# A change to a kernel

A Trainium2 kernel in raw Bass. Each change is traced through the code before it is run; then its result is given, and at the end why.

## The inputs

From the reference program:

~~~python
D_MODEL = 1024
BATCH = 1
SEQ = 512
DEPTH = 1
GRID_W = 64
HEAD_DIM = 64
N_HEADS_DIL = 8
N_HEADS_NA = 8
WIDTH_DIL = N_HEADS_DIL * HEAD_DIM
WIDTH_NA = N_HEADS_NA * HEAD_DIM
DIL_PATTERNS = ((128, 1), (512, 4), (2048, 16))
QUERY_BLOCK = 64
NA_ROWS_MAX = 8
NA_COLS = 16
T5_BUCKETS = 32
T5_MAX_DISTANCE = 1024
D_FF = 2816
CONV_WIDTH = 3
RMS_EPS = 1e-6
IN_SPLITS = (WIDTH_DIL, WIDTH_DIL, WIDTH_DIL, WIDTH_NA, WIDTH_NA, WIDTH_NA, D_MODEL, D_MODEL)
IN_COLS = sum(IN_SPLITS)
DEPTH_2 = 2
CTX_LEN = 256
N_BRANCH = 3
BRANCH_W = 1024
Q_BLOCK = 128
EPS = 1e-6
ROPE_BASE = 10000.0
NEG_INF = -1e30
MLA_HEADS = 8
MLA_NOPE = 64
MLA_ROPE = 32
MLA_V = 128
MLA_Q_RANK = 384
MLA_KV_RANK = 256
DIFF_HEADS = 8
DIFF_HD = 64
DIFF_V = 2 * DIFF_HD
SWA_HEADS = 16
SWA_KV_HEADS = 4
SWA_GROUP = SWA_HEADS // SWA_KV_HEADS
SWA_HD = 64
WINDOW = 128
D_IN = sum(IN_SPLITS_2)
_drawn_inputs = setup_inputs
def setup_inputs(seed=0):
    out = dict(first_inputs(seed))
    for name, value in second_inputs(seed + 1).items():
        if name != "x":
            out[name + "_2"] = value
    return out
def setup_inputs(seed=0):
    import zlib
    import numpy as np
    out = dict(_drawn_inputs(seed))
    spreads = {}
    factors = {'g_mix': 8.0,
     'g_ffn': 3.898,
     'conv_b': 8.0,
     'g_final': 2.714,
     'b_mod_2': 5.188,
     'norm_g_2': 5.635,
     'mla_q_norm_2': 8.0,
     'mla_kv_norm_2': 8.0,
     'diff_lq1_2': 2.911,
     'diff_lk1_2': 8.0,
     'diff_lk2_2': 6.283,
     'diff_subln_2': 8.0,
     'swa_sink_2': 8.0,
     'final_norm_2': 2.865}
    for name, (base, spread) in spreads.items():
        noise = np.random.default_rng([zlib.crc32(name.encode()), seed]).standard_normal(out[name].shape)
        drawn = base * np.exp(spread * noise) if base else spread * noise
        out[name] = __import__('jax').numpy.asarray(drawn.astype(out[name].dtype))
    for name, factor in factors.items():
        out[name] = (out[name] * factor).astype(out[name].dtype)
    return out
~~~

## The kernel

This version passes the check below. Parts that the changes do not touch are left out, as marked.

~~~python
import math
from itertools import islice
from contextlib import ExitStack
import numpy as np
import concourse.bass as bass
from concourse import mybir
F32 = mybir.dt.float32
F32R = mybir.dt.float32r
ACT = mybir.ActivationFunctionType
ALU = mybir.AluOpType
AXX = mybir.AxisListType.X
D = 1024
NK = D // 128
# ... lines 14 to 71 left out
class Stage:
    def __init__(self, kind, **kw):
        self.kind = kind
        self.p = kw
        self.base = {}
    def __getitem__(self, key):
        return self.p.get(key)
    def at(self, base):
        self.base = dict(base)
        return self
def plan():
    st = [Stage("setup"), Stage("mod"), Stage("norm", what="h1", nk=8, size=D, ctx=False)]
    units = dict(n=4, nh=3, subs=1, cq=False, first=True, unroll=1)
    st += [Stage("units", name="dil", nn=5, items=8, chunks=8, **units), Stage("units", name="na", nn=4, items=8, chunks=8, **units)]
    st += [Stage("merge", name="mix", subs=2, ctx=False), Stage("out", name="first", ctx=False)]
    st += [Stage("norm", what="h2", nk=8, size=D, ctx=False), Stage("up"), Stage("down")]
    st += [Stage("norm", what="gfinal", nk=8, size=D, ctx=False)]
    for l in range(2):
# ... lines 90 to 92 left out
        if cq:
            st += [Stage("ctxload")]
        st += [Stage("norm", what="layer", nk=8, size=D, ctx=True, l=l)]
        st += [Stage("pre", **com)]
        st += [Stage("norm", what="qn", nk=3, size=384, ctx=cq, l=l), Stage("norm", what="kvn", nk=2, size=256, ctx=True, l=l)]
        st += [Stage("units", name="mla", n=8, nh=1, nn=1, subs=1, items=ni, chunks=nc, unroll=2, **com)]
        st += [Stage("merge", name="merge", r=0, subs=1, ctx=cq, l=l)]
        st += [Stage("units", name="diff", n=8, nh=4, nn=0, subs=1, items=2 * ni, chunks=nc, unroll=1, **com)]
        st += [Stage("merge", name="merge", r=1, subs=1, ctx=cq, l=l)]
        st += [Stage("swapre", **com)]
        st += [Stage("units", name="swa", n=8, nh=2, nn=0, subs=2, items=ni, chunks=nc, unroll=1, **com)]
        st += [Stage("merge", name="merge", r=2, subs=1, ctx=cq, l=l)]
        if cq:
            st += [Stage("ctxload")]
        st += [Stage("out", name="layer", ctx=cq, l=l)]
    st += [Stage("norm", what="final", nk=8, size=D, ctx=False), Stage("store")]
# ... lines 109 to 112 left out
    keys = ("h n square square_mm rstd scaled high x_t mm_ev rope_in rope_mm roped q_mm k_mm kv_ev vt_in vt_mm v_ev z_ev tanh scores maxed exped normed "
            "pt_act pt_dve transposed o_done o_sq o_ss o_rs y bias merged up_ev gelu out_ev ctx_in").split()
# ... lines 115 to 117 left out
    for i, s in enumerate(st):
        s.base = dict(now)
# ... lines 120 to 125 left out
        elif k == "units":
            n, subs = s["n"], s["subs"]
            add(s, h=n * s["nh"], n=n * s["nn"], scores=n * subs * s["items"], maxed=n * subs * s["items"],
# ... lines 129 to 135 left out
            if s["name"] == "diff":
# ... lines 137 to 139 left out
        elif k == "merge":
            if s["subs"] == 2 or s["r"] == 2:
                s.p["h_end"] = now["h"] + 8 * s["subs"]
            add(s, h=8 * s["subs"], n=8 * s["subs"], tanh=8 * s["subs"], merged=8 * s["subs"])
        elif k == "out":
            add(s, n=8, out_ev=8)
        elif k == "up":
            s.p["h_end"] = now["h"] + 44
# ... lines 148 to 156 left out
    totals = dict(now)
    return st, totals
# ... lines 159 to 170 left out
def program(nc, w, out, scratch_t5, scratch_na):
    stages, totals = plan()
    ctx = ExitStack()
    with ctx:
        def sb(name, shape, dt=F32):
            return ctx.enter_context(nc.sbuf_tensor(name, shape, dt))
# ... lines 177 to 184 left out
        WRAW = sb("w_raw", [128, 2, NK, 128])
        WR = sb("w_high", [128, 2, NK, 128], F32R)
        WL = sb("w_low", [128, 2, NK, 128], F32R)
# ... lines 188 to 193 left out
        PP = sb("probs", [128, 5120])
# ... lines 195 to 236 left out
        def sem(name):
            return ctx.enter_context(nc.semaphore(name))
        S = {k: sem("s_" + k) for k in totals if k not in ("h", "n")}
        s_raw = [sem("s_raw0"), sem("s_raw1")]
        s_plain = [sem("s_plain0"), sem("s_plain1")]
        s_high = sem("s_whigh")
        s_low = sem("s_wlow")
        s_h = sem("s_split_done")
# ... lines 245 to 268 left out
        def cnt(s, key, t, per, off):
            return t * per + (s.base[key] + off)
        def slot(s, ring, off):
            return (s.base[ring] + off) % 2
        def half(s, ring, t, per, off):
            assert per % 2 == 0 or isinstance(t, int)
            if isinstance(t, int):
                return (t * per + s.base[ring] + off) // 2
            return t * (per // 2) + (s.base[ring] + off) // 2
        def load_split(sp, s, t, per, off, parts):
            if not isinstance(t, int) or s.base["h"] + t * per + off >= 2:
                sp.wait_ge(s_low, cnt(s, "h", t, per, off - 1))
            k = slot(s, "h", off) if not isinstance(t, int) else (s.base["h"] + t * per + off) % 2
            for dst, src in parts:
                sp.dma_start(WRAW[:, k, dst[0], dst[1]], src).then_inc(s_raw[k], 16)
        def cols(wv, c0, n=128, at=0):
            return [((slice(4 * a, 4 * a + 4), slice(at, at + n)), wv[:, 4 * a:4 * a + 4, bass.ds(c0, n)]) for a in (1, 0)]
        def load_plain(sp, s, t, per, off, parts):
            if not isinstance(t, int) or s.base["n"] + t * per + off >= 2:
                sp.wait_ge(s_n, cnt(s, "n", t, per, off - 1))
            k = slot(s, "n", off) if not isinstance(t, int) else (s.base["n"] + t * per + off) % 2
# ... lines 290 to 339 left out
        def sp_stage(sp, s):
# ... lines 341 to 345 left out
            elif k == "units":
                n, nh = s["n"], s["nh"]
# ... lines 348 to 370 left out
                elif name == "diff":
# ... lines 372 to 382 left out
            elif k == "merge":
                if s["subs"] == 2:
                    def body(t, u, i):
                        for j in range(2):
                            if not (isinstance(i, int) and i + j == 0):
# ... lines 388 to 397 left out
            elif k == "out":
                wv = wo1 if l is None else wo2[l]
# ... lines 400 to 418 left out
                    load_split(sp, s, 0, 0, g, [((slice(0, 8), slice(64 * a, 64 * a + 64)), src) for a in range(2)])
                for j in range(2):
                    load_split(sp, s, 0, 0, 4 + j, cols(win2[l], C_SV + 128 * j))
        def raw_slot(s, t, per, off):
            return (s.base["h"] + t * per + off) % 2 if isinstance(t, int) else slot(s, "h", off)
        def act_high(act, s, t, per, off):
            k = raw_slot(s, t, per, off)
            g = s.base["h"] + off + (t * per if isinstance(t, int) else 2)
            if s["h_end"] is not None and isinstance(t, int) and g >= s["h_end"]:
                return
            act.wait_ge(s_raw[k], half(s, "h", t, per, off) * 32 + 32)
# ... lines 430 to 442 stand in the diff
            k = raw_slot(s, t, per, off)
            pe.wait_ge(s_low, cnt(s, "h", t, per, off + 1))
            last = None
            for lo, n, ps in groups:
                for kc in range(NK):
                    trio = [(WR[:, k, kc, 0:m], HR[:, kc, lo:lo + n]), (WR[:, k, kc, 0:m], HL[:, kc, lo:lo + n]),
                            (WL[:, k, kc, 0:m], HR[:, kc, lo:lo + n])]
                    for j, (a, b) in enumerate(trio):
                        last = mm(ps, a, b, start=kc == 0 and j == 0, stop=kc == NK - 1 and j == 2)
                    if kc < NK - 1 or lo != groups[-1][0]:
                        yield
            last.then_inc(s_h, 1)
            yield
        def pe_split(*a, **kw):
            for _ in split_steps(*a, **kw):
                pass
        def few(steps, n):
            for _ in range(n):
# ... lines 461 to 470 left out
        def mod_block(*a):
            for _ in mod_steps(*a):
                pass
        def plain_slot(s, t, per, off):
            return (s.base["n"] + t * per + off) % 2 if isinstance(t, int) else slot(s, "n", off)
# ... lines 476 to 486 left out
        def items_of(s, i, sub):
# ... lines 488 to 498 left out
            maps = 2 if name == "diff" else 1
            for qt in range(4):
                for m in range(maps):
                    if name == "mla":
                        r, kk = slice(0, 96), KB[0:96, 0, :]
                    elif name == "diff":
                        r = slice(64 * m, 64 * m + 64)
                        kk = KB[r, 0, :]
                    else:
                        r = slice(64 * sub, 64 * sub + 64)
# ... lines 509 to 524 left out
            if cq:
                for qt in range(2):
                    for m in range(maps):
                        if name == "mla":
                            r, kk = slice(0, 96), KB[0:96, 0, :]
                        elif name == "diff":
                            r = slice(64 * m, 64 * m + 64)
                            kk = KB[r, 0, :]
                        else:
                            r = slice(64 * sub, 64 * sub + 64)
# ... lines 535 to 540 left out
        def chunks_of(s, i, sub):
# ... lines 542 to 549 left out
            if name == "swa":
                r = slice(64 * sub, 64 * sub + 64)
# ... lines 552 to 575 left out
        def done_by(n, n_side, idx):
            return max(n_side - TAIL, 0) * idx // (n - 1)
        def pe_scores(pe, s, t, u, i, sub, side, n_side):
            ui, per = s["unroll"], s["unroll"] * s["subs"]
            pe.wait_ge(S["y"], cnt(s, "y", t, per, u * s["subs"] + sub))
            n = s["items"]
            for idx, it in enumerate(items_of(s, i, sub)):
                o = (u * s["subs"] + sub) * n + idx
                if idx >= 2:
                    pe.wait_ge(S["exped"], cnt(s, "exped", t, per * n, o - 1))
                b = 2048 + 1024 * (idx % 2)
# ... lines 587 to 595 left out
                if idx:
                    few(side, done_by(n, n_side, idx) - done_by(n, n_side, idx - 1))
            for _ in side:
                pass
        def act_exps(act, s, t, u, i, sub, splits):
            n, per = s["items"], s["unroll"] * s["subs"] * s["items"]
            for idx, it in enumerate(items_of(s, i, sub)):
                o = (u * s["subs"] + sub) * n + idx
                for at, args in splits:
                    if at == idx:
                        act_high(act, *args)
                act.wait_ge(S["maxed"], cnt(s, "maxed", t, per, o + 1))
                b = 2048 + 1024 * (idx % 2)
                src = it["dst"] if s["first"] else PS[:, b + it["lo"]:b + it["hi"]]
                if s["name"] == "swa":
# ... lines 611 to 617 stand in the diff
            def maxima(idx):
                it, o = its[idx], (u * s["subs"] + sub) * n + idx
                dve.wait_ge(S["scores"], cnt(s, "scores", t, per, o + 1))
                b = 2048 + 1024 * (idx % 2)
                src = PS[:, b + it["lo"]:b + it["hi"]]
                if s["first"]:
                    v.tensor_tensor_reduce(out=it["dst"], in0=src, in1=it["bias"], scale=1.0, scalar=-3.0e38, op0=ALU.add, op1=ALU.max,
                                           accum_out=MX[:, idx:idx + 1])
                    v.drain()
                    v.tensor_scalar(NM[:, idx:idx + 1], MX[:, idx:idx + 1], -1.0, None, ALU.mult).then_inc(S["maxed"], 1)
                elif s["name"] == "swa":
                    h = 2 * i + sub
                    v.tensor_reduce(MX[:, idx:idx + 1], src, AXX, ALU.max, negate=True)
                    v.drain()
                    v.tensor_tensor(NM[:, idx:idx + 1], MX[:, idx:idx + 1], NSK[:, s["l"], h:h + 1], ALU.min).then_inc(S["maxed"], 1)
                else:
                    v.tensor_reduce(NM[:, idx:idx + 1], src, AXX, ALU.max, negate=True).then_inc(S["maxed"], 1)
            def normalise(idx):
                it, o = its[idx], (u * s["subs"] + sub) * n + idx
                dve.wait_ge(S["exped"], cnt(s, "exped", t, per, o + 1))
                one = slice(idx, idx + 1)
                if s["name"] == "swa":
                    v.tensor_tensor(SL[:, one], SL[:, one], SE[:, one], ALU.add)
                    v.drain()
                v.reciprocal(RL[:, one], SL[:, one])
                v.drain()
                if it["map"] == 0:
                    v.tensor_scalar(it["dst"], it["dst"], RL[:, one], None, ALU.mult).then_inc(S["normed"], 1)
                else:
                    v.tensor_scalar(RL[:, one], RL[:, one], NLAM[:, s["l"]:s["l"] + 1], None, ALU.mult)
                    v.drain()
# ... lines 649 to 657 stand in the diff
            normalise(n - 1)
        def pe_values(pe, s, t, u, i, sub, beside=lambda: None, side=iter(()), first=0, n_side=1):
            n, per = s["chunks"], s["unroll"] * s["subs"]
            chs = chunks_of(s, i, sub)
            po = u * s["subs"] + sub
            def turn(c):
                for j, tile in enumerate(chs[c][0]):
                    b = 2048 + 1024 * (c % 2) + 128 * j
                    last = nc.tensor.transpose(PS[:, b:b + 128], tile, ident[:, :])
                last.then_inc(S["transposed"], 1)
            def product(c):
# ... lines 669 to 686 left out
        def evac_pt(eng, s, t, u, i, sub, which, after=None):
            n, per = s["chunks"], s["unroll"] * s["subs"]
            po = u * s["subs"] + sub
            chs = chunks_of(s, i, sub)
            for c in range(which, n, 2):
# ... lines 692 to 697 left out
                if after is not None:
# ... lines 699 to 704 left out
        SCALE = {"dil": 0.125, "na": 0.125, "mla": 96.0 ** -0.5, "diff": 0.125, "swa": 0.125}
        def qk_steps(pe, s, t, u, i, ahead):
# ... lines 707 to 728 left out
            else:
                yield from split_steps(pe, s, t, s["nh"], 0, 128, tgroups(0, cq))
                if ahead and name == "diff":
# ... lines 732 to 734 left out
                yield from split_steps(pe, s, t, s["nh"], 1, 128, tgroups(2, not s["first"]))
        def side_plan(s):
            q = {"mla": 3}.get(s["name"], 8) * (2 if s["cq"] else 1)
            k = {"mla": 4, "swa": 0}.get(s["name"], 8 if s["first"] else 16)
            at = min([idx for idx in range(s["items"]) if done_by(s["items"], q + k, idx) >= q] + [s["items"]])
            return q + k, at + 1
        def pe_rope(pe, s, t, u, name):
# ... lines 742 to 744 left out
            nr = 2 if name == "diff" else 1
# ... lines 746 to 751 left out
        def v_steps(pe, s, t, u, i):
# ... lines 753 to 759 left out
            pe.wait_ge(S["roped"], cnt(s, "roped", t, ui * (2 if name == "diff" else 1), (u + 1) * (2 if name == "diff" else 1)))
# ... lines 761 to 780 left out
        def pe_proj_z(pe, s, t, u, i):
# ... lines 782 to 787 left out
            elif name == "diff":
                pe_split(pe, s, t, 4, 3, 128, tgroups(2, s["cq"]))
        def act_proj_qk(act, s, t, u, i, first=False):
# ... lines 791 to 800 left out
            per = s["nh"]
# ... lines 802 to 810 left out
                act_high(act, s, t, per, 2)
            act.wait_ge(s_h, cnt(s, "h", t, per, 2))
            for d, p in evac_cols(s, 2, KB[:, 0, :], not s["first"]):
                last = act.activation(d, p, ACT.Copy)
            last.then_inc(S["rope_in"], 1)
        def dve_rope(dve, s, key_off, t, per, x, rows, b, cos, sin):
            dve.wait_ge(S["rope_mm"], cnt(s, "rope_mm", t, per, key_off + 1))
            v = nc.vector
            tmp = EB[0:rows, 0, 0:LAT]
            v.tensor_tensor(x, x, cos, ALU.mult)
            v.tensor_tensor(tmp, PS[0:rows, 512 * b:512 * b + 512], sin, ALU.mult)
# ... lines 822 to 837 stand in the diff
                dve_rope(dve, s, 2 * u, t, 2 * ui, Q[:, 0:LAT], 128, 0, TAB["cos_hd"][:, :], TAB["sin_hd"][:, :])
                dve_rope(dve, s, 2 * u + 1, t, 2 * ui, KB[:, 0, 0:LAT], 128, 2, TAB["cos_hd"][:, :], TAB["sin_hd"][:, :])
        def act_proj_v(act, s, t, u, i, first=False):
            if s["name"] in ("mla", "swa"):
                return
            if first:
                act_high(act, s, t, s["nh"], 3)
            act.wait_ge(s_h, cnt(s, "h", t, s["nh"], 3))
            for d, p in evac_cols(s, 0, v_features(s), not s["first"]):
                last = act.activation(d, p, ACT.Copy)
# ... lines 848 to 862 stand in the diff
        def z_off(s, u):
            return {"mla": (2, u), "diff": (4, 3), "swa": (2, 1)}[s["name"]]
        def act_proj_z(act, s, t, u, i):
            if s["first"]:
                return
            per, off = z_off(s, u)
            if s["name"] != "swa":
                act_high(act, s, t, per, off + 1)
            act.wait_ge(s_h, cnt(s, "h", t, per, off + 1))
            po = {"mla": u, "diff": u, "swa": 2 * u}[s["name"]]
            act.wait_ge(S["y"], cnt(s, "y", t, s["unroll"] * s["subs"], po))
            for d, p in evac_cols(s, 2, Z, s["cq"]):
                last = act.activation(d, p, ACT.Tanh, scale=0.5)
            last.then_inc(S["tanh"], 1)
        def dve_proj_z(dve, s, t, u, i):
# ... lines 878 to 885 stand in the diff
            last.then_inc(S["z_ev"], 1)
            nc.vector.drain()
        def dve_output(dve, s, t, u, i, sub):
            name, cq, per = s["name"], s["cq"], s["unroll"] * s["subs"]
            po = u * s["subs"] + sub
            v = nc.vector
            if name != "diff":
                dve.wait_ge(S["o_done"], cnt(s, "o_done", t, per, po + 1))
            if s["first"]:
                yk = i + (0 if name == "dil" else 4)
                v.tensor_copy(Y[:, yk, 0:LAT], bank(5)).then_inc(S["y"], 1)
                return
            r = slice(64 * sub, 64 * sub + 64) if name == "swa" else slice(0, 128)
            groups = [(0, LAT, 5)] + ([(LAT, CTX, 7)] if cq else [])
            if name == "diff":
# ... lines 901 to 908 left out
            for lo, n, b in groups:
                src = EB[:, 0, lo:lo + n] if name == "diff" else PS[r, 512 * b:512 * b + n]
                dst = Y[r, bass.ds(i, 1), lo:lo + n].rearrange("p a t -> p (a t)") if not isinstance(i, int) else Y[r, i, lo:lo + n]
# ... lines 912 to 940 left out
        def moved(s):
            m = Stage(s.kind, **s.p)
            m.base = dict(s.base)
            for key, per in (("h", s["nh"]), ("n", s["nn"]), ("v_ev", 1), ("vt_in", 1), ("vt_mm", 1), ("z_ev", 1), ("rope_in", 1), ("tanh", 1), ("kv_ev", 1),
                             ("roped", 2 if s["name"] == "diff" else 1), ("rope_mm", 2 if s["name"] == "diff" else 1), ("y", s["subs"])):
                m.base[key] += per
            return m
        def splits(s, nxt, t, u, sub):
            name = s["name"]
            if name == "mla":
                return []
            if name == "swa":
                return [(0, (s, t, 2, 2) if sub == 0 else (nxt, t, 2, 1))]
            return [(0, (nxt, t, s["nh"], 1)), (side_plan(s)[1], (nxt, t, s["nh"], 2))]
        def pe_units(pe, s):
            name = s["name"]
            nxt = moved(s)
            def prologue():
                for _ in qk_steps(pe, s, 0, 0, 0, False):
                    pass
                pe_rope(pe, s, 0, 0, name)
                for _ in v_steps(pe, s, 0, 0, 0):
# ... lines 963 to 979 left out
            def wait_q(t, u):
                if s["first"]:
                    pe.wait_ge(S["rope_in"], cnt(s, "rope_in", t, s["unroll"], u + 1))
                else:
                    m = 2 if name == "diff" else 1
                    pe.wait_ge(S["roped"], cnt(s, "roped", t, s["unroll"] * m, (u + 1) * m))
            def step(t, u, i):
                wait_q(t, u)
                if name == "swa":
                    pe_scores(pe, s, t, u, i, 0, swa_z(t, u, i), nz)
                    pe_values(pe, s, t, u, i, 0)
                    pe_scores(pe, s, t, u, i, 1, qk_steps(pe, nxt, t, u, i + 1, True), n_side)
                    pe_values(pe, s, t, u, i, 1, lambda: pe_rope(pe, nxt, t, u, name))
                    return
                pe_scores(pe, s, t, u, i, 0, qk_steps(pe, nxt, t, u, i + 1, True), n_side)
                for _ in late_mods(i, (0,)):
                    pass
                values = v_steps(pe, nxt, t, u, i + 1)
# ... lines 998 to 1000 left out
                else:
                    pe_values(pe, s, t, u, i, 0, lambda: pe_rope(pe, nxt, t, u, name), values, 3)
                for rest in (mods, values, late_mods(i, (3,))):
                    for _ in rest:
                        pass
                if name == "diff":
                    pe_oss(pe, s, t, u, i)
                pe_proj_z(pe, nxt, t, u, i + 1)
                pe_turn_v(pe, nxt, t, u)
                for _ in late_mods(i, (4,)):
                    pass
            def epilogue(t, u, i):
# ... lines 1013 to 1019 left out
                for _ in mods:
# ... lines 1021 to 1024 left out
                if name == "diff":
# ... lines 1026 to 1044 left out
        def act_units(act, s):
            name = s["name"]
            nxt = moved(s)
# ... lines 1048 to 1055 left out
            def step(t, u, i):
                act_exps(act, s, t, u, i, 0, splits(s, nxt, t, u, 0))
                if s["first"]:
                    load_bias(act, s, i + 1)
                if name == "swa":
                    evac_pt(act, s, t, u, i, 0, 0, lambda c: act_proj_z(act, s, t, u, i) if c == 0 else None)
                    act_exps(act, s, t, u, i, 1, splits(s, nxt, t, u, 1))
                    act_proj_qk(act, nxt, t, u, i + 1)
                    evac_pt(act, s, t, u, i, 1, 0)
                    return
                act_proj_qk(act, nxt, t, u, i + 1)
                evac_pt(act, s, t, u, i, 0, 0, lambda c: act_high(act, nxt, t, 4, 3) if name == "diff" and c == 2 else None)
                if name == "diff":
                    act_osq(act, s, t, u, i)
                act_proj_v(act, nxt, t, u, i + 1)
                act_proj_z(act, nxt, t, u, i + 1)
            def epilogue(t, u, i):
                act_exps(act, s, t, u, i, 0, splits(s, nxt, t, u, 0) if name == "swa" else [])
# ... lines 1074 to 1079 left out
                if name == "diff":
# ... lines 1081 to 1086 left out
            else:
                units(act, s, prologue, step, epilogue)
        def dve_bias(dve, s, i):
            if s["first"]:
                per = 16 if s["name"] == "dil" else 64
                dve.wait_ge(S["bias"], s.base["bias"] + per * (i + 1))
            if s["name"] == "na":
                for j in range(2):
                    bt = BT[:, j, :].rearrange("p (a c) -> p a c", c=64)
                    nc.vector.tensor_tensor(bt, bt, TAB["colmask"][:, :].unsqueeze(1).to_broadcast([128, 14, 64]), ALU.add)
                nc.vector.drain()
        def dve_units(dve, s):
# ... lines 1099 to 1120 stand in the diff
                evac_pt(dve, s, t, u, i, 0, 1, beside)
                dve_output(dve, s, t, u, i, 0)
                dve_proj_v(dve, nxt, t, u, i + 1)
# ... lines 1124 to 1136 stand in the diff
                prologue()
                for i in range(7):
                    step(i, 0, i)
                epilogue(7, 0, 7)
            else:
                units(dve, s, prologue, step, epilogue)
            if name == "na":
                dve.wait_ge(s_n, s.base["n"] + 16)
                modulation(nc.vector, 16, 48, bank(1, 64), V_BADA + 16)
                modulation(nc.vector, 48, 52, bank(1, 8, 64), V_BMOD)
                nc.vector.drain()
                norm_scale(nc.vector, 1, 32, 0, V_GFFN)
# ... lines 1149 to 1174 left out
        def act_norm(act, s):
            nk = s["nk"]
            if s["what"] in ("h1", "h2", "layer"):
                act_high(act, Stage("first", h_end=None).at(s.base), 0, 0, 0)
# ... lines 1179 to 1187 left out
            last.then_inc(S["rstd"], 1)
            if s["what"] in ("h1", "h2", "layer"):
                for kc in range(nk):
                    act.wait_ge(S["scaled"], s.base["scaled"] + kc + 1)
                    for x, lo, n, a, b in norm_source(s, kc):
                        last = act.activation(HR[:, kc, lo:lo + n], TU[:, kc % 2, lo:lo + n], ACT.Identity, bias=b)
                    last.then_inc(S["high"], 1)
        def dve_norm(dve, s):
            v = nc.vector
            dve.wait_ge(S["rstd"], s.base["rstd"] + 1)
            n0 = TOK if s["ctx"] else LAT
# ... lines 1199 to 1206 stand in the diff
                    v.scalar_tensor_tensor(out=HL[:, kc, lo:lo + n], in0=TU[:, kc % 2, lo:lo + n], scalar=b,
                                           in1=HR[:, kc, lo:lo + n].bitcast(F32), op0=ALU.add, op1=ALU.subtract)
                v.drain()
            for kc in range(s["nk"]):
                for x, lo, n, a, b in norm_source(s, kc):
                    dst = TU[:, kc % 2, lo:lo + n] if split else x
                    last = v.scalar_tensor_tensor(out=dst, in0=x, scalar=a, in1=RS[:, lo:lo + n], op0=ALU.mult, op1=ALU.mult)
                if split:
                    last.then_inc(S["scaled"], 1)
                    if kc:
                        low(kc - 1)
            if split:
                low(s["nk"] - 1)
        def pe_stage(pe, s):
# ... lines 1221 to 1249 left out
            elif k == "merge":
                subs = s["subs"]
                def body(t, u, i):
                    for j in range(subs):
                        off = u * subs + j
                        gb = j if subs == 2 else 0
                        if subs == 2:
                            if s.base["tanh"] + j > 0 or not isinstance(t, int):
# ... lines 1258 to 1262 left out
                        if s.base["merged"] + off > 0:
                            pe.wait_ge(S["merged"], cnt(s, "merged", t, 2, off))
# ... lines 1265 to 1275 left out
            elif k == "out":
                def body(t, u, i):
                    kk = pe_wait_plain(pe, s, t, 2, u)
                    if s.base["out_ev"] > 0 or not isinstance(t, int):
# ... lines 1280 to 1292 left out
            elif k == "up":
                def body(t, u, i):
                    for j in range(2):
                        if not (isinstance(i, int) and i < 2):
# ... lines 1297 to 1350 left out
        def act_stage(act, s):
# ... lines 1352 to 1357 left out
                act.activation(CS[:, 1, :, 1], VT[:, V_CC:V_CC + 8], ACT.Tanh, scale=0.5).then_inc(s_cs, 1)
                act.wait_ge(s_setup, 5)
                act.activation(LT[:, :], LT[:, :], ACT.Exp).then_inc(s_ref, 1)
            elif k == "norm":
                act_norm(act, s)
            elif k == "units":
                act_units(act, s)
            elif k == "merge":
                subs = s["subs"]
                def body(t, u, i):
                    for j in range(subs):
                        off = u * subs + j
                        act_high(act, s, t, 2, off + 1)
                        act.wait_ge(s_h, cnt(s, "h", t, 2, off + 1))
                        if s.base["merged"] + off >= 2 or not isinstance(t, int):
                            act.wait_ge(S["merged"], cnt(s, "merged", t, 2, off - 1))
                        for d, p in evac_cols(s, j if subs == 2 else 0, SQ[:, off % 2, :], s["ctx"]):
                            last = act.activation(d, p, ACT.Tanh, scale=0.5)
                        last.then_inc(S["tanh"], 1)
                if subs == 2:
                    body(0, 0, 0)
                    with act.Fori(1, 7) as t:
                        body(t, 0, t)
                    body(7, 0, 7)
                elif s["r"] == 2:
                    with act.Fori(0, 3) as t:
                        for u in range(2):
                            body(t, u, t * 2 + u)
                    for u in range(2):
# ... lines 1387 to 1415 left out
        def dve_stage(dve, s):
            k, l = s.kind, s["l"]
            v = nc.vector
            if k == "setup":
# ... lines 1420 to 1449 left out
                for ll in range(2):
                    li = 0.8 - 0.6 * math.exp(-0.3 * ll)
                    v.tensor_tensor(NLAM[:, ll:ll + 1], LT[:, 2 * ll + 1:2 * ll + 2], LT[:, 2 * ll:2 * ll + 1], ALU.subtract)
# ... lines 1453 to 1458 left out
            elif k == "mod":
                dve.wait_ge(s_mod, 4)
                modulation(v, 0, 16, PS[:, 0:32], V_BADA)
                v.drain()
                norm_scale(v, 0, 8, 0, V_GMIX)
            elif k == "norm":
                dve_norm(dve, s)
            elif k == "units":
                dve_units(dve, s)
            elif k == "merge":
                subs = s["subs"]
# ... lines 1470 to 1476 stand in the diff
                        groups = evac_cols(s, 2 + j if subs == 2 else 2, SQ[:, off % 2, :], s["ctx"])
                        for d, p in groups:
                            v.scalar_tensor_tensor(out=d, in0=d, scalar=1.0, in1=p, op0=ALU.add, op1=ALU.mult)
                        v.drain()
                        nn = TOK if s["ctx"] else LAT
                        dst = M[:, i, 0:nn] if isinstance(i, int) else M[:, bass.ds(i, 1), 0:nn].rearrange("p a t -> p (a t)")
                        if fresh:
                            v.tensor_scalar(dst, SQ[:, off % 2, 0:nn], 0.5, None, ALU.mult).then_inc(S["merged"], 1)
                        else:
                            v.scalar_tensor_tensor(out=dst, in0=SQ[:, off % 2, 0:nn], scalar=0.5, in1=dst, op0=ALU.mult, op1=ALU.add)\
                             .then_inc(S["merged"], 1)
# ... lines 1488 to 1501 left out
            elif k == "out":
                g0 = 16 if l is None else 64 + 24 * l
# ... lines 1504 to 1507 left out
                        big = XT if lo == 0 else CT
                        dst = big[:, bass.ds(i, 1), :].rearrange("p a t -> p (a t)")
                        gate = MOD[:, bass.ds(i + g0, 1), c]
                        last = v.scalar_tensor_tensor(out=dst, in0=ps, scalar=gate, in1=dst, op0=ALU.mult, op1=ALU.add)
                    last.then_inc(S["out_ev"], 1)
                repeat(dve, 8, 2, body)
            elif k == "up":
                def gated(t, u, i):
                    dve.wait_ge(S["gelu"], cnt(s, "gelu", t, 2, u + 1))
                    b = 1024 * (u % 2)
                    v.tensor_tensor(F[:, bass.ds(i, 1), :].rearrange("p a t -> p (a t)"), PP[:, b:b + 512], PP[:, b + 512:b + 1024], ALU.mult)
# ... lines 1519 to 1525 stand in the diff
                        c = i + NF * j
                        cw = [VT[:, bass.ds(c + b, 1)] for b in (V_CW0, V_CW1, V_CW2, V_CB)]
                        v.tensor_scalar(U, ps, cw[1], cw[3], ALU.mult, ALU.add)
                        v.drain()
                        v.scalar_tensor_tensor(out=U[:, 1:512], in0=ps[:, 0:511], scalar=cw[0], in1=U[:, 1:512], op0=ALU.mult, op1=ALU.add)
                        v.drain()
                        v.scalar_tensor_tensor(out=U[:, 0:511], in0=ps[:, 1:512], scalar=cw[2], in1=U[:, 0:511], op0=ALU.mult, op1=ALU.add)\
# ... lines 1533 to 1539 stand in the diff
                    for u in range(2):
                        body(t, u, t * 2 + u)
                for u in range(2):
                    body(NF // 2 - 1, u, NF - 2 + u)
                gated(NF // 2 - 1, 1, NF - 1)
                dve.wait_ge(s_n, s.base["n"] + 44)
                modulation(v, 52, 96, bank(7, 88), V_BMOD + 4)
                v.drain()
                for a, (m0, c, g) in enumerate(((56, 0, V_NG), (56, 1, V_NG), (80, 0, V_NG + 8), (80, 1, V_NG + 8))):
                    norm_scale(v, a + 2, m0, c, g)
            elif k == "down":
                for hf in range(2):
                    dve.wait_ge(s_n, s.base["n"] + 11 * (hf + 1))
                    for m in range(4):
                        kc = 4 * hf + m
                        v.scalar_tensor_tensor(out=XT[:, kc, :], in0=bank(kc), scalar=MOD[:, 40 + kc, 0:1], in1=XT[:, kc, :],
# ... lines 1556 to 1562 stand in the diff
                    for d, p in evac_cols(s, 2 * (j % 2), dst, s["cq"] or j >= 3, rows):
                        last = v.tensor_copy(d, p)
                    last.then_inc(S["mm_ev"], 1)
                v.drain()
                dve_rope(dve, s, 0, 0, 1, Q[0:96, 0:LAT], 96, 0, TAB["cos_mla"][:, :], TAB["sin_mla"][:, :])
# ... lines 1568 to 1574 stand in the diff
                        v.tensor_copy(KB[:, j, :], PS[:, 512 * b:512 * b + TOK]).then_inc(S["mm_ev"], 1)
                    else:
                        v.tensor_copy(PP[:, TOK * (j - 4):TOK * (j - 3)], PS[:, 512 * b:512 * b + TOK]).then_inc(S["mm_ev"], 1)
                v.drain()
                for g in range(4):
                    dve_rope(dve, s, g, 0, 1, KB[:, g, 0:LAT], 128, 4 + g, TAB["cos_hd"][:, :], TAB["sin_hd"][:, :])
                for e in range(2):
                    dve.wait_ge(S["vt_mm"], s.base["vt_mm"] + e + 1)
                    v.tensor_copy(VB[:, :, 128 * e:128 * e + 128], PS[:, 1024 * e:1024 * e + TOK].rearrange("p (a d) -> p a d", d=128))
            elif k == "ctxload":
                for j in range(4):
                    dve.wait_ge(S["x_t"], s.base["x_t"] + 8 + j + 1)
# ... lines 1587 to 1595 left out
        block = ctx.enter_context(nc.Block())
        @block.sync
        def _(sp):
            for s in stages:
                sp_stage(sp, s)
            o = out[0].rearrange("(a p) d -> p a d", p=128)
            for a in range(4):
                sp.wait_ge(s_out, 2 * a + 2)
                sp.dma_start(o[:, a, :], YM[:, 1024 * a:1024 * a + 1024]).then_inc(s_load, 16)
            sp.wait_ge(s_load, sum_loads + 64)
            sp.wait_ge(s_scr, 160)
        @block.tensor
        def _(pe):
            for s in stages:
                pe_stage(pe, s)
                fence(pe, s)
        @block.scalar
        def _(act):
# ... lines 1614 to 1619 stand in the diff
                dve_stage(dve, s)
                fence(dve, s)
INPUTS = ("x c w_ada b_ada g_mix w_in rel_bias na_rpb w_branch_dil w_branch_na w_out g_ffn w_up conv_w conv_b w_down g_final "
          "c_2 ctx_2 c_ctx_2 w_mod_2 b_mod_2 norm_g_2 w_in_2 mla_q_norm_2 mla_w_uq_2 mla_kv_norm_2 mla_w_ukv_2 diff_lq1_2 diff_lk1_2 "
          "diff_lq2_2 diff_lk2_2 diff_subln_2 swa_sink_2 w_branch_2 w_out_2 final_norm_2").split()
def kernel(**inputs):
    import numpy as _np
    import concourse.bacc as _bacc
    from concourse import mybir as _mybir
    from concourse.bass_utils import run_bass_kernel_spmd as _run
    nc = _bacc.Bacc("TRN2", target_bir_lowering=False, num_devices=1)
# ... lines 1631 to 1643 left out
~~~

## The check

Each version is built for the chip and then run in the instruction-level simulator with its race detector on. The run must end, and the outputs must be finite and agree with the reference within bounds. A version can fail by a data race, a semaphore race, a deadlock, NaN or inf, wrong values, a read of memory that it has not written, or a refusal by the build. The simulator fills memory that was never written with NaN and refuses most reads of bytes that still belong to an earlier tile.

## Change 1, to the kernel above

~~~diff
--- before.py
+++ after.py
@@ -430,13 +430,11 @@
             if g >= 2:
                 act.wait_ge(s_h, cnt(s, "h", t, per, off - 1))
             act.activation(WR[:, k], WRAW[:, k], ACT.Copy).then_inc(s_high, 1)
-        def dve_low(dve, s, t, per, off):
-            k = raw_slot(s, t, per, off)
-            g = s.base["h"] + off + (t * per if isinstance(t, int) else 2)
-            if s["h_end"] is not None and isinstance(t, int) and g >= s["h_end"]:
-                return
-            dve.wait_ge(s_high, cnt(s, "h", t, per, off + 1))
-            nc.vector.tensor_tensor(WL[:, k], WRAW[:, k], WR[:, k].bitcast(F32), ALU.subtract).then_inc(s_low, 1)
+        def pool_lows(pool):
+            for g in range(totals["h"]):
+                k = g % 2
+                pool.wait_ge(s_high, g + 1)
+                nc.gpsimd.tensor_tensor(WL[:, k], WRAW[:, k], WR[:, k].bitcast(F32), ALU.subtract).then_inc(s_low, 1)
         def mm(*a, **kw):
             return nc.tensor.matmul(*a, **kw)
         def split_steps(pe, s, t, per, off, m, groups):
@@ -611,7 +609,7 @@
                     h = 2 * i + sub
                     act.activation(SE[:, idx:idx + 1], NM[:, idx:idx + 1], ACT.Exp, bias=SK[:, s["l"], h:h + 1])
                 act.activation(it["dst"], src, ACT.Exp, bias=NM[:, idx:idx + 1], accum_out=SL[:, idx:idx + 1]).then_inc(S["exped"], 1)
-        def dve_softmax(dve, s, t, u, i, sub, splits):
+        def dve_softmax(dve, s, t, u, i, sub):
             n, per = s["items"], s["unroll"] * s["subs"] * s["items"]
             its = items_of(s, i, sub)
             v = nc.vector
@@ -649,9 +647,6 @@
                     v.scalar_tensor_tensor(out=it["acc"], in0=it["dst"], scalar=RL[:, one], in1=it["acc"], op0=ALU.mult,
                                            op1=ALU.add).then_inc(S["normed"], 1)
             for idx in range(n):
-                for at, args in splits:
-                    if at + 1 == idx:
-                        dve_low(dve, *args)
                 maxima(idx)
                 if idx:
                     normalise(idx - 1)
@@ -822,16 +817,11 @@
             v.drain()
             v.tensor_tensor(x, x, tmp, ALU.add).then_inc(S["roped"], 1)
             v.drain()
-        def dve_proj_qk(dve, s, t, u, i, first=False):
+        def dve_proj_qk(dve, s, t, u, i):
             name, ui = s["name"], s["unroll"]
             if name == "mla":
                 dve_rope(dve, s, u, t, ui, Q[0:96, 0:LAT], 96, 0, TAB["cos_mla"][:, :], TAB["sin_mla"][:, :])
                 return
-            per = s["nh"]
-            if first:
-                dve_low(dve, s, t, per, 1)
-                if name != "swa":
-                    dve_low(dve, s, t, per, 2)
             if name == "swa":
                 dve_rope(dve, s, u, t, ui, Q[:, 0:LAT], 128, 0, TAB["cos_hd"][:, :], TAB["sin_hd"][:, :])
             if name == "diff":
@@ -848,15 +838,13 @@
             last.then_inc(S["vt_in"], 1)
             if s["first"] and not first:
                 act_high(act, s, t, s["nh"], 3)
-        def dve_proj_v(dve, s, t, u, i, first=False):
+        def dve_proj_v(dve, s, t, u, i):
             name = s["name"]
             if name == "swa":
                 return
             if name == "mla":
                 dve.wait_ge(s_n, cnt(s, "n", t, 2, u + 1))
             else:
-                if s["first"] or first:
-                    dve_low(dve, s, t, s["nh"], 3)
                 dve.wait_ge(S["vt_mm"], cnt(s, "vt_mm", t, s["unroll"], u + 1))
             nt = 4 if s["first"] else 6
             nc.vector.tensor_copy(VB[:, 0:nt, 0:128], PS[:, 0:128 * nt].rearrange("p (a d) -> p a d", d=128)).then_inc(S["v_ev"], 1)
@@ -878,8 +866,6 @@
             if s["first"]:
                 return
             per, off = z_off(s, u)
-            if s["name"] != "swa":
-                dve_low(dve, s, t, per, off + 1)
             dve.wait_ge(S["tanh"], cnt(s, "tanh", t, s["unroll"], u + 1))
             for d, p in evac_cols(s, 2, Z, s["cq"]):
                 last = nc.vector.scalar_tensor_tensor(out=d, in0=d, scalar=1.0, in1=p, op0=ALU.add, op1=ALU.mult)
@@ -1099,22 +1085,20 @@
             name = s["name"]
             nxt = moved(s)
             def prologue():
-                dve_proj_qk(dve, s, 0, 0, 0, True)
-                dve_proj_v(dve, s, 0, 0, 0, True)
+                dve_proj_qk(dve, s, 0, 0, 0)
+                dve_proj_v(dve, s, 0, 0, 0)
                 if name != "swa":
                     dve_proj_z(dve, s, 0, 0, 0)
             def step(t, u, i):
                 def beside(c):
                     if c == 1:
                         dve_proj_qk(dve, nxt, t, u, i + 1)
-                    if c == 3 and name == "diff":
-                        dve_low(dve, nxt, t, 4, 3)
                 dve_bias(dve, s, i)
-                dve_softmax(dve, s, t, u, i, 0, splits(s, nxt, t, u, 0))
+                dve_softmax(dve, s, t, u, i, 0)
                 if name == "swa":
                     evac_pt(dve, s, t, u, i, 0, 1, lambda c: dve_proj_z(dve, s, t, u, i) if c == 3 else None)
                     dve_output(dve, s, t, u, i, 0)
-                    dve_softmax(dve, s, t, u, i, 1, splits(s, nxt, t, u, 1))
+                    dve_softmax(dve, s, t, u, i, 1)
                     evac_pt(dve, s, t, u, i, 1, 1, beside)
                     dve_output(dve, s, t, u, i, 1)
                     return
@@ -1124,13 +1108,13 @@
                 dve_proj_z(dve, nxt, t, u, i + 1)
             def epilogue(t, u, i):
                 dve_bias(dve, s, i)
-                dve_softmax(dve, s, t, u, i, 0, splits(s, nxt, t, u, 0) if name == "swa" else [])
+                dve_softmax(dve, s, t, u, i, 0)
                 if name == "swa":
                     dve_proj_z(dve, s, t, u, i)
                 evac_pt(dve, s, t, u, i, 0, 1)
                 dve_output(dve, s, t, u, i, 0)
                 if name == "swa":
-                    dve_softmax(dve, s, t, u, i, 1, [])
+                    dve_softmax(dve, s, t, u, i, 1)
                     evac_pt(dve, s, t, u, i, 1, 1)
                     dve_output(dve, s, t, u, i, 1)
             if name == "swa":
@@ -1199,8 +1183,6 @@
             v.reciprocal(RS[:, 0:n0], RS[:, 0:n0])
             v.drain()
             split = s["what"] in ("h1", "h2", "layer")
-            if split:
-                dve_low(dve, Stage("first", h_end=None).at(s.base), 0, 0, 0)
             def low(kc):
                 dve.wait_ge(S["high"], s.base["high"] + kc + 1)
                 for x, lo, n, a, b in norm_source(s, kc):
@@ -1470,7 +1452,6 @@
                 def body(t, u, i):
                     for j in range(subs):
                         off = u * subs + j
-                        dve_low(dve, s, t, 2, off + 1)
                         dve.wait_ge(S["tanh"], cnt(s, "tanh", t, 2, off + 1))
                         dve.wait_ge(s_n, cnt(s, "n", t, 2, off + 1))
                         fresh = j == 0 if subs == 2 else s["r"] == 0
@@ -1519,7 +1500,6 @@
                     v.drain()
                 def body(t, u, i):
                     for j in range(2):
-                        dve_low(dve, s, t, 4, 2 * u + j + 2)
                         dve.wait_ge(s_h, cnt(s, "h", t, 4, 2 * u + j + 1))
                         b = 1024 * u + 512 * j
                         U, ps = PP[:, b:b + 512], bank(2 * u + j)
@@ -1533,7 +1513,6 @@
                          .then_inc(S["up_ev"], 1)
                         if j == 0 and not (isinstance(i, int) and i == 0):
                             gated(t, u - 1, i - 1)
-                dve_low(dve, s, 0, 4, 1)
                 for u in range(2):
                     body(0, u, u)
                 with dve.Fori(1, NF // 2 - 1) as t:
@@ -1556,7 +1535,6 @@
                                                op0=ALU.mult, op1=ALU.add)
             elif k == "pre":
                 for j in range(6):
-                    dve_low(dve, s, 0, 0, j + 1)
                     dve.wait_ge(s_h, s.base["h"] + j + 1)
                     rows = slice(0, 96) if j == 5 else slice(0, 128)
                     dst = Q if j == 5 else M[:, j, :]
@@ -1568,7 +1546,6 @@
                 v.tensor_copy(KB[64:96, 0, :], Q[64:96, :])
             elif k == "swapre":
                 for j in range(6):
-                    dve_low(dve, s, 0, 0, j + 1)
                     dve.wait_ge(s_h, s.base["h"] + j + 1)
                     b = 2 * (j % 2)
                     if j < 4:
@@ -1614,6 +1591,9 @@
             for s in stages:
                 act_stage(act, s)
                 fence(act, s)
+        @block.gpsimd
+        def _(pool):
+            pool_lows(pool)
         @block.vector
         def _(dve):
             for s in stages:
~~~

### Trace

1. The diff, hunk by hunk.
- Hunk 1: `dve_low` is deleted. `pool_lows` computes `WL[:, k] = WRAW[:, k] - WR[:, k]` on GpSimd for g in `range(totals["h"])`, k = g % 2. It waits on `s_high` and increments `s_low`.
- Hunks 2, 3: `dve_softmax` loses `splits` and its `dve_low` call.
- Hunks 4 to 6: `dve_proj_qk`, `dve_proj_v` and `dve_proj_z` lose their `dve_low` calls; the first two lose `first`.
- Hunks 7, 8: the callers in `dve_units` are adjusted, and the `c == 3` call for diff goes.
- Hunks 9 to 14: the calls go from `dve_norm`, merge, up (two), pre and swapre.
- Hunk 15: `@block.gpsimd` runs `pool_lows`, with no `fence`.

2. Legality. `WRAW`, `WR` and `WL` all come from `sb(...)`, so there is no PSUM operand. The Trainium skill, "GPSIMD Engine Reference", gives fp32 `tensor_tensor` as a GpSimd operation and forbids only PSUM. The inputs are F32 (`WR` is bitcast) and each operand is 128 × 8 × 128. The output `WL` is F32R; the Trainium skill does not say whether GpSimd may write float32r. A refusal by the build remains possible but does not follow from the code. Overlap with VectorE only contends for the shared port, which blocks rather than corrupts.

3. Counts. Does `totals["h"]` match the number of `s_high` increments? `act_high` returns early when `g >= s["h_end"]`, and where `h_end` is set it is `now["h"] + 8 * subs` or `now["h"] + 44`, so no block past the stage's count is made there. The old `dve_low` had the same guard and waited `s_high >= cnt(h, off + 1)`, which is global index g plus 1, on slot g % 2. The new loop issues the same pairs: g=0 waits 1 on slot 0, g=1 waits 2 on slot 1, the last waits `totals["h"]`. `split_steps` consumes block g with `s_low >= g + 1`, and `plan` counts exactly those blocks in `h`. Every GpSimd wait is therefore one the old code also had met.

4. Can `s_high` be met by the wrong increment? Only ScalarE increments it, from one FIFO queue, once per block. Value g+1 is block g. Closed.

5. Reads on GpSimd.
- `WR[:, k]` is written by `act.activation(WR[:, k], WRAW[:, k], ACT.Copy).then_inc(s_high, 1)`, which `pool.wait_ge(s_high, g + 1)` covers.
- `WRAW[:, k]` is written by two DMAs, and ScalarE waited `s_raw[k] >= half * 32 + 32` before that activation, so the order is transitive.

6. Overwrites, ring of two, for g = 2 (slot 0).
- `WL[:, 0]` was read by the matmuls of block 0. `act_high` waits `s_h >= cnt(h, off - 1)` = 1 before high 2, and GpSimd waits for `s_high >= 3`. Ordered.
- `WR[:, 0]` was read by low 0. High 2 waits for `s_h >= 1`; those matmuls followed `pe.wait_ge(s_low, ... off + 1)` = 1, so low 0 had completed.
- `WRAW[:, 0]` was read by low 0 and high 0. `load_split` waits `s_low >= cnt(h, off - 1)` = 1.
- For a middle block g = 51 (slot 1) the values are `s_h >= 50`, `s_low >= 50`, `s_high >= 52`, the same pattern.

7. Neighbours on GpSimd. That page warns that consecutive Pool instructions are no barrier between cores. Low g and low g+1 use different slots, and neither reads the other's output. Low g+2 rewrites `WL[:, k]` only after `s_high >= g + 3`, which follows `s_h >= g + 1`, which follows `s_low >= g + 1`. Can `s_low` count out of order? High g+1 waits only for `s_h >= g`, so lows g and g+1 can both be queued. Each core handles its own 16 partitions of g before g+1, and an instruction completes when all eight cores are done, so the increments arrive in order. The last increment is consumed by `split_steps` of the last block, so the missing `fence` leaves nothing in flight.

8. Deadlock. GpSimd waits only on `s_high`, and each low is now issued no later than ScalarE allows. VectorE only loses waits. No new cycle forms.

9. Waits removed from VectorE. Each `dve_low(g)` carried `s_high >= g + 1`, which implied ScalarE's earlier work and `s_h >= g - 1`. Each following instruction needs its own cover.
- `dve_norm`: `low` waits `S["high"]`, and the stage begins with `S["rstd"]`. The `TU[:, kc % 2]` rewrite at kc = 2 follows `low(0)`, which waited `high >= 1`.
- merge: `tanh >= off + 1` and `s_n >= off + 1` follow at once. `act_high(off + 1)` precedes that Tanh in ScalarE's queue, so the `tanh` wait is the stronger one.
- pre and swapre: the removed wait for block j+1 implied `s_h >= base + j`; the next line waits `base + j + 1`.
- `dve_proj_z`: `S["tanh"]` again follows `act_high(off + 1)` in `act_proj_z`.
- `dve_proj_qk`: `dve_rope` waits `S["rope_mm"]`; `pe_rope`'s own waits are left out.
- `dve_proj_v`: `S["vt_mm"]` covers the PSUM read. For `s["first"]` outside the prologue, the removed wait implied the copy that increments `vt_in`; the transposes behind `vt_mm` consume that copy, in `pe_turn_v`, which is left out.
- `dve_softmax`: `maxima` waits `scores` and `normalise` waits `exped`.

10. The removals in the other direction. `s_low` used to tell TensorE that VectorE had passed a point in its program. Does a PSUM bank or `PP` reuse rest on that?
- up: block g writes `bank(2u + j)`, a ring of four, last read by VectorE at g−4. Line `if not (isinstance(i, int) and i < 2):` guards a wait from exactly g = 4, and `up_ev` exists for that; the wait itself is left out.
- up, `PP[:, b:b+512]`: at i=2, j=0 VectorE rewrites the half that `gated` used for i=0. `gated(i=0)` ran in body i=1 after `S["gelu"]`, earlier on the same queue, with a drain.
- merge: `S["merged"]` is waited on by both TensorE and ScalarE.
- pre: banks `2 * (j % 2)` are reused at j+2. `mm_ev` is incremented on each evacuation; its waiter is left out.
- units dil, na and diff: block `off=0` writes bank 0 (banks 0–1 with `cq`) as side work in `pe_scores`. In step i, those banks were last read by `dve_proj_v`'s copy (`v_ev`) and `dve_rope`. The old low for `off=0` was issued after that copy, in `dve_proj_z` for diff, and before it for dil and na. For diff, `if ahead and name == "diff"` shows explicit handling before banks 2–3, and side steps start only at idx ≥ 1. The exact waits are left out.

11. Could an `s_low` increment have served as completion at all? It fired when the low finished on VectorE's FIFO queue, so it did order earlier VectorE reads before TensorE's write. For dil and na the low came before the `VB` copy, so an explicit wait must already exist for that copy. The dedicated semaphores `v_ev`, `z_ev`, `mm_ev`, `up_ev`, `roped` and `merged` cover every evacuation named in step 10. No printed line shows an access ordered by `s_low` alone.

12. Weighing. The new engine's accesses are closed by printed lines. The riskiest is GpSimd's rewrite of `WL[:, k]` against the matmuls of block g−2, closed by `act.wait_ge(s_h, cnt(s, "h", t, per, off - 1))` together with `pool.wait_ge(s_high, g + 1)`. Two risks remain, neither shown by the code: a PSUM reuse in pre, swapre or units that relied on VectorE's `s_low` increment, which would be a data race, and a refusal of the float32r output on GpSimd. The values computed are the same subtraction. The forecast is a pass.

Verdict before the run: it passes the check (chance of passing: 57 in 100).

### Result

The version failed with a data race.

~~~text
RaceCondition: Single-core race (core 0)
WRITE(probs) without proper synchronization with prior op READ(probs) which is DVE instruction #463, but this WRITE is only synchronized with DVE instructions through #461.
Prior Instruction I-15576 : DVE TensorScalarPtr out=[dt.float32@y_and_merged_set:R[DVE_tmp_15564][[12288, 128], [1, 512]]] in=[dt.float32@probs_set+768:[[5120, 128], [1, 512]], 0.5, dt.float32@y_and_merged_set:R[DVE_tmp_15564][[12288, 128], [1, 512]]] op0=AluOpType.mult reverse0=False op1=AluOpType.add reverse1=False apply_transpose=False is_tensor_scalar_addr=False is_scalar_tensor_tensor=True is_tensor_tensor_scan=False negate_second_output=False  update:S[s_merged]++1
Current Instruction I-11930 : ACT Activation wait:S[s_split_done]>=40 out=[dt.float32@probs_set+768:[[5120, 128], [1, 512]]] in=[dt.float32@ps_set+512:[[4096, 128], [1, 512]], 0, 0.5, 0] func=ActivationFunctionType.Tanh  update:S[s_tanh]++1
~~~

## Trying a fix

DVE #463 is merge's last read of `SQ[:, 1]` (probs+768), which increments `s_merged`. ACT's Tanh rewrites that slot, knowing DVE only through #461. Its `s_split_done>=40` is 24 + 2·7 + 2: base 24 from two `units` stages of 12 blocks, `t=7`, `off=1`. There `s.base["merged"] + off >= 2` reads 0 + 1 and ignores `t`, and 7 is an int, so the `merged` wait is skipped. Before the change, `dve_low` for block 39 followed block 13's merged read, and TensorE's `s_low` wait carried that order. A repair can supply `merged >= 14`; counting `t` in ACT's guard does. At `off=0` TensorE's earlier `merged >= 13` already covers slot 0 and its banks. TensorE's own `off=1` wait holds. Later merges start at 16 or more and always wait.

~~~diff
--- before.py
+++ after.py
@@ -1352,5 +1352,5 @@
                         act_high(act, s, t, 2, off + 1)
                         act.wait_ge(s_h, cnt(s, "h", t, 2, off + 1))
-                        if s.base["merged"] + off >= 2 or not isinstance(t, int):
+                        if not isinstance(t, int) or s.base["merged"] + 2 * t + off >= 2:
                             act.wait_ge(S["merged"], cnt(s, "merged", t, 2, off - 1))
                         for d, p in evac_cols(s, j if subs == 2 else 0, SQ[:, off % 2, :], s["ctx"]):
~~~

At `t=7` the guard now holds, so ACT waits for `merged` 13 and then 14 before rewriting the two slots; at `t=0` it still skips both waits. The awaited increments need no later Tanh, so no cycle forms, and later increments come behind the counted ones. The main risk is a second order that only `s_low` gave, hidden so far, in the left-out waits of `pre`, `swapre`, `mla`, `diff` or `swa`. Chance of passing: 66 in 100.

The patched version passed the check.

The run confirms that the wait skipped on the last integer trip was the fault, and shows no second race in `pre`, `swapre` or the later `units` stages; the patched version was not run on a chip. The patch cures the fault and gives up no part of the change. The wait for 13 at `off=0` is more than is needed there. The `out` guard, `if s.base["out_ev"] > 0 or not isinstance(t, int):`, ignores `t` in the same way and deserves the same check; which of its trips have an integer `t` is in left-out lines, and the run showed no race there.

## Why change 1 failed

The rule, from the message: a write needs a semaphore chain from the other engine's earlier read. Here VectorE's queue position and `s_low` gave that chain; GpSimd's increment for block 39 does not carry VectorE's progress through #463. The Trainium skill, "Trainium Architecture — The Big Picture", calls unsynchronised access a real hazard, so a lagging VectorE on a chip could read the next Tanh output in place of its gated product (not run).

The trace in hindsight. Step 10 asked the right question and closed it too early: "merge: `S["merged"]` is waited on by both TensorE and ScalarE." It assumed that the waits are emitted on every trip and did not evaluate their guards on the peeled ones. TensorE's guard, `s.base["merged"] + off > 0`, also skips off = 0 in this stage.

Step 11's "No printed line shows an access ordered by `s_low` alone" is therefore false, as is its claim that `merged` covers this reuse. Step 12 named this kind of race but placed it in pre, swapre or units, on PSUM; it fell in merge, on SBUF. The other stated risk, the float32r output on GpSimd, stands in the patched version and was not refused.

To carry over. When a semaphore's increment moves to another engine, list every buffer reuse that the old engine's queue position ordered, and evaluate the guard of each explicit wait meant to cover it on every trip, the peeled ones included.
